# A change to a kernel

A Trainium2 kernel in Tile for eight cores. Each change is traced through the code before it is run; then its result is given, and at the end why.

## The reference

~~~python
import jax, jax.numpy as jnp
from jax import lax
import numpy as np
D_MODEL = 1024
BATCH = 1
SEQ = 1024
DEPTH = 1
MEM_LEN = 256
HEAD_DIM = 64
POOL_WINDOWS = (2, 4, 8, 16)
POOL_GROUPS = len(POOL_WINDOWS)
POOL_WIDTH = D_MODEL // 4
POOL_CH = POOL_WIDTH // POOL_GROUPS
SB_WIDTH = D_MODEL // 2
SB_HEADS = SB_WIDTH // HEAD_DIM
MEM_HEADS = 4
MEM_WIDTH = D_MODEL // 4
MEM_HEAD_DIM = MEM_WIDTH // MEM_HEADS
MIX_WIDTH = POOL_WIDTH + SB_WIDTH + MEM_WIDTH
IN_SPLITS = (POOL_WIDTH, POOL_WIDTH, SB_WIDTH, SB_WIDTH, SB_WIDTH, SB_WIDTH, MEM_WIDTH, MEM_WIDTH)
IN_WIDTH = sum(IN_SPLITS)
Q_BLOCK = 128
EPS = 1e-6
kernel_name = "hybrid_pool_stickbreak_memory_layer"
def rmsnorm(x, g):
    xf = x.astype(jnp.float32)
    y = xf * lax.rsqrt(jnp.mean(xf * xf, axis=-1, keepdims=True) + EPS)
    return (y * g.astype(jnp.float32)).astype(x.dtype)
def pool_mixer(u, pool_w, pool_scale):
    B, S, _ = u.shape
    uf = u.astype(jnp.float32).reshape(B, S, POOL_GROUPS, POOL_CH)
    csum = jnp.concatenate([jnp.zeros_like(uf[:, :1]), jnp.cumsum(uf, axis=1)], axis=1)
    t = jnp.arange(S)
    means = []
    for g, w in enumerate(POOL_WINDOWS):
        lo = jnp.maximum(t + 1 - w, 0)
        win_sum = csum[:, 1:, g] - csum[:, lo, g]
        count = (t + 1 - lo).astype(jnp.float32)
        means.append(win_sum / count[None, :, None])
    pooled = (jnp.stack(means, axis=2) - uf).astype(u.dtype)
    y = jnp.einsum('bsgc,gcd->bsgd', pooled, pool_w)
    return y.reshape(B, S, POOL_WIDTH) * pool_scale
def stick_breaking_attention(q, k, v):
    B, S, H, Dh = q.shape
    scale = Dh ** -0.5
    outs = []
    for i in range(S // Q_BLOCK):
        q0 = i * Q_BLOCK
        kv_len = q0 + Q_BLOCK
        qb = q[:, q0:kv_len]
        kb = k[:, :kv_len]
        vb = v[:, :kv_len]
        z = jnp.einsum('bqhd,bkhd->bhqk', qb, kb).astype(jnp.float32) * scale
        t_idx = q0 + jnp.arange(Q_BLOCK)
        s_idx = jnp.arange(kv_len)
        mask = s_idx[None, :] < t_idx[:, None]
        log_beta = jax.nn.log_sigmoid(z)
        log_1m_beta = jnp.where(mask, jax.nn.log_sigmoid(-z), 0.0)
        cum = jnp.cumsum(log_1m_beta, axis=-1)
        log_a = log_beta + cum[..., -1:] - cum
        a = jnp.where(mask, jnp.exp(log_a), 0.0)
        outs.append(jnp.einsum('bhqk,bkhd->bqhd', a.astype(v.dtype), vb))
    return jnp.concatenate(outs, axis=1)
def memory_attention(q, mem_k, mem_v, q_norm_g, k_norm_g):
    q = rmsnorm(q, q_norm_g)
    mem_k = rmsnorm(mem_k, k_norm_g)
    s = jnp.einsum('bqhd,bmhd->bhqm', q, mem_k).astype(jnp.float32) * (q.shape[-1] ** -0.5)
    p = jax.nn.softmax(s, axis=-1)
    return jnp.einsum('bhqm,bmhd->bqhd', p.astype(mem_v.dtype), mem_v)
def setup_float32(seed: int = 0) -> dict:
    key = jax.random.key(0)
    ks = jax.random.split(key, 12)
    f32 = jnp.float32
    x = jax.random.normal(ks[0], (BATCH, SEQ, D_MODEL), f32)
    mem = jax.random.normal(ks[1], (BATCH, MEM_LEN, D_MODEL), f32)
    norm_g = 1.0 + 0.02 * jax.random.normal(ks[2], (DEPTH, D_MODEL), f32)
    w_in = jax.random.normal(ks[3], (DEPTH, D_MODEL, IN_WIDTH), f32) * D_MODEL ** -0.5
    pool_w = jax.random.normal(ks[4], (DEPTH, POOL_GROUPS, POOL_CH, POOL_CH), f32) * POOL_CH ** -0.5
    pool_scale = 1.0 + 0.1 * jax.random.normal(ks[5], (DEPTH, POOL_WIDTH), f32)
    mem_norm_g = 1.0 + 0.02 * jax.random.normal(ks[6], (DEPTH, D_MODEL), f32)
    w_mem_kv = jax.random.normal(ks[7], (DEPTH, D_MODEL, 2 * MEM_WIDTH), f32) * D_MODEL ** -0.5
    q_norm_g = 1.0 + 0.02 * jax.random.normal(ks[8], (DEPTH, MEM_HEAD_DIM), f32)
    k_norm_g = 1.0 + 0.02 * jax.random.normal(ks[9], (DEPTH, MEM_HEAD_DIM), f32)
    w_out = jax.random.normal(ks[10], (DEPTH, MIX_WIDTH, D_MODEL), f32) * MIX_WIDTH ** -0.5
    return {"x": x, "mem": mem, "norm_g": norm_g, "w_in": w_in, "pool_w": pool_w,
            "pool_scale": pool_scale, "mem_norm_g": mem_norm_g, "w_mem_kv": w_mem_kv,
            "q_norm_g": q_norm_g, "k_norm_g": k_norm_g, "w_out": w_out}
def reference_float32(x, mem, norm_g, w_in, pool_w, pool_scale, mem_norm_g, w_mem_kv, q_norm_g, k_norm_g, w_out):
    B, S, _ = x.shape
    M = mem.shape[1]
    split_points = list(np.cumsum(IN_SPLITS)[:-1])
    for l in range(DEPTH):
        h = rmsnorm(x, norm_g[l])
        proj = jnp.einsum('bsd,de->bse', h, w_in[l])
        (pool_v, pool_gate, sb_q, sb_k, sb_v, sb_gate,
         mem_q, mem_gate) = jnp.split(proj, split_points, axis=-1)
        y_pool = pool_mixer(pool_v, pool_w[l], pool_scale[l]) * jax.nn.silu(pool_gate)
        heads = lambda t: t.reshape(B, S, SB_HEADS, HEAD_DIM)
        y_sb = stick_breaking_attention(heads(sb_q), heads(sb_k), heads(sb_v)).reshape(B, S, SB_WIDTH)
        y_sb = y_sb * jax.nn.silu(sb_gate)
        mkv = jnp.einsum('bmd,de->bme', rmsnorm(mem, mem_norm_g[l]), w_mem_kv[l])
        mem_k, mem_v = jnp.split(mkv, 2, axis=-1)
        mem_k = mem_k.reshape(B, M, MEM_HEADS, MEM_HEAD_DIM)
        mem_v = mem_v.reshape(B, M, MEM_HEADS, MEM_HEAD_DIM)
        y_mem = memory_attention(mem_q.reshape(B, S, MEM_HEADS, MEM_HEAD_DIM), mem_k, mem_v,
                                 q_norm_g[l], k_norm_g[l]).reshape(B, S, MEM_WIDTH)
        y_mem = y_mem * jax.nn.silu(mem_gate)
        mixed = jnp.concatenate([y_pool, y_sb, y_mem], axis=-1)
        x = x + jnp.einsum('bse,ed->bsd', mixed, w_out[l])
    return x
_drawn_inputs = setup_float32
def setup_float32(seed=0):
    import zlib
    import numpy as np
    out = dict(_drawn_inputs(seed))
    spreads = {}
    factors = {'norm_g': 5.183, 'mem_norm_g': 8.0, 'q_norm_g': 8.0, 'k_norm_g': 8.0}
    for name, (base, spread) in spreads.items():
        noise = np.random.default_rng([zlib.crc32(name.encode()), seed]).standard_normal(out[name].shape)
        drawn = base * np.exp(spread * noise) if base else spread * noise
        out[name] = __import__('jax').numpy.asarray(drawn.astype(out[name].dtype))
    for name, factor in factors.items():
        out[name] = (out[name] * factor).astype(out[name].dtype)
    return out
def setup_inputs():
    return {k: jnp.asarray(v).astype(jnp.bfloat16) for k, v in setup_float32(0).items()}
def reference(**inputs):
    out = reference_float32(**{k: v.astype(jnp.float32) for k, v in inputs.items()})
    return jax.tree.map(lambda v: v.astype(jnp.bfloat16), out)
~~~

## The kernel

This version passes the check below.

~~~python
import concourse.bass as bass
from concourse import mybir
from concourse.libnrt import PhysicalAddress, get_dma_mask_from_physical, logical_to_physical_core_id
BF = mybir.dt.bfloat16
F16 = mybir.dt.float16
F32 = mybir.dt.float32
ALU = mybir.AluOpType
ACT = mybir.ActivationFunctionType
EPS = 1e-6
GROUPS = [list(range(8))]
ENG = mybir.EngineType
LO, HI = slice(0, 64), slice(64, 128)
def input_shard_spec():
    return {}
def kernel(tc, ins, outs):
    nc = tc.nc
    x = ins["x"][0]
    mem = ins["mem"][0]
    w_in = ins["w_in"][0]
    w_kv = ins["w_mem_kv"][0]
    w_out = ins["w_out"][0]
    out = outs[0][0]
    with (
        tc.sbuf_pool(name="sb", bufs=1) as P,
        tc.psum_pool(name="ps", bufs=1) as PS,
        tc.manual_schedule(engines={ENG.Activation, ENG.PE, ENG.DVE, ENG.Pool, ENG.SP}),
    ):
        V, G, A, T = nc.vector, nc.gpsimd, nc.scalar, nc.tensor
        def psum(tag, shape=(128, 512), dt=F32):
            return PS.tile(list(shape), dt, name=tag, tag=tag, bufs={"z": 4, "p": 1, "o": 1, "y": 2}[tag])
        A.preload_act_table_set("natural_log_exp_and_others")
        xT = P.tile([128, 2, 8, 512], BF, name="xT")
        rows = P.tile([19, 128], BF, name="rows")
        dummy = P.tile([128, 512], BF, name="dummy")
        V.memset(dummy[:], 0.0)
        V.memset(rows[:], 0.0)
        nc.sync.dma_start_transpose(out=xT[:, 0, :, 0:256], in_=x[0:256, :])
        nc.sync.dma_start(out=rows[8:16], in_=ins["mem_norm_g"][0].rearrange("(c p) -> c p", p=128))
        nc.sync.dma_start(out=rows[16:17, 0:64], in_=ins["q_norm_g"][:, :])
        nc.sync.dma_start_transpose(out=xT[:, 0, :, 256:512], in_=x[256:512, :])
        A.dma_start(out=rows[0:8], in_=ins["norm_g"][0].rearrange("(c p) -> c p", p=128))
        epst = P.tile([128, 1], F32, name="epst")
        V.memset(epst[:], EPS)
        pid = nc.partition_id()
        g4 = pid % 4
        hf = pid // 4
        w_r = w_in.rearrange("(c p) e -> p c e", p=128)
        wA = P.tile([128, 4, 8, 64], BF, name="wA")
        def load_wA(j):
            A.dma_start(out=wA[:, j], in_=w_r[:, :, bass.ds(pid * 64 + (512, 1024, 2048, 1536)[j], 64)])
        load_wA(0)
        load_wA(1)
        for b in range(2):
            nc.sync.dma_start_transpose(out=xT[:, 1, :, b * 256:(b + 1) * 256], in_=x[512 + b * 256:768 + b * 256, :])
        ones = P.tile([128, 128], BF, name="ones")
        G.memset(ones[:], 1.0 / 1024)
        idm = P.tile([128, 128], BF, name="idm")
        G.memset(idm[:], 1.0)
        ident = P.tile([128, 128], BF, name="ident")
        G.affine_select(out=ident[:], in_=idm[:], pattern=[[-1, 128]], compare_op=ALU.is_equal, fill=0.0, base=0, channel_multiplier=1)
        n8 = P.tile([128, 128], F16, name="n8")
        G.memset(n8[:], -8.0)
        tri = P.tile([128, 128], F16, name="tri")
        G.affine_select(out=tri[:], in_=n8[:], pattern=[[-1, 128]], compare_op=ALU.is_ge, fill=0.0, base=0, channel_multiplier=1)
        m01 = P.tile([128, 128], F16, name="m01")
        o16 = P.tile([128, 128], F16, name="o16")
        G.memset(o16[:], 1.0)
        G.affine_select(out=m01[:], in_=o16[:], pattern=[[1, 128]], compare_op=ALU.is_gt, fill=0.0, base=0, channel_multiplier=-1)
        zer = P.tile([128, 128], BF, name="zer")
        G.memset(zer[:], 0.0)
        nmask = P.tile([128, 128], BF, name="nmask")
        G.affine_select(out=nmask[:], in_=zer[:], pattern=[[1, 128]], compare_op=ALU.is_gt, fill=-1e30, base=0, channel_multiplier=-1)
        id16 = P.tile([128, 128], F16, name="id16")
        G.tensor_copy(id16[:], ident[:])
        ones64 = P.tile([128, 64], BF, name="ones64")
        G.memset(ones64[:], 1.0 / 64)
        sp = [P.tile([128, 512], F16, name=f"sp{i}") for i in range(12)]
        Tt = {i: P.tile([128, 512], F16, name=f"T{i}") for i in (0, 1, 4, 5, 6, 7, 8, 9)}
        G.memset(sp[3][:, 256:384], 0.0)
        G.memset(Tt[1][:, 128:256], 0.0)
        G.memset(sp[11][:, 256:384], 0.0)
        G.memset(Tt[9][:, 128:256], 0.0)
        G.memset(Tt[8][:, 0:128], 0.0)
        val = P.tile([128, 8], F32, name="val")
        eye8 = P.tile([128, 2, 4, 8], F32, name="eye8")
        G.memset(eye8[:], 0.0)
        for c in range(3):
            G.memset(eye8[:, :, c + 1:4, c:c + 1], 1.0)
        G.memset(eye8[:, 1, :, 3:4], 1.0)
        G.memset(eye8[:, 1, :, 5:6], 512.0)
        for g in range(4):
            G.memset(eye8[:, :, g, 4:5], 0.5 ** (g + 1))
            G.memset(eye8[:, :, g, 6:7], 2.0 ** (g + 1))
        fix = P.tile([128, 16], F32, name="fix")
        G.iota(fix[:], pattern=[[1, 16]], base=1, channel_multiplier=0, allow_small_or_imprecise_dtypes=True)
        W = [P.tile([128, 1056], F16, name=f"W{i}") for i in range(4)]
        for w in W[0:3]:
            G.memset(w[HI, 528:1056], 0.0)
        every = P.tile([128, 2, 8, 512], BF, name="every")
        pd = psum("y")
        def warm(n):
            for i in range(n):
                T.matmul(pd[:], lhsT=dummy[:, 0:128], rhs=dummy[:], start=True, stop=True)
        warm(6)
        pc = psum("p", (128, 8), BF)
        T.transpose(pc[:, 0:8], rows[0:8], ident[0:8, 0:8])
        gc = P.tile([128, 16], BF, name="gc")
        V.tensor_copy(gc[:, 0:8], pc[:])
        warm(5)
        gcb = lambda lo: gc[:, lo:lo + 8].unsqueeze(2).broadcast_to([128, 8, 64])
        gA = P.tile([128, 8, 4, 64], F16, name="gA")
        gB = P.tile([128, 8, 4, 64], F16, name="gB")
        gM = P.tile([128, 8, 2, 64], F16, name="gM")
        def rsqrt(dst, src, bias=EPS):
            A.activation(dst, src, ACT.Ln, bias=epst[:] if bias else 0.0)
            A.activation(dst, dst, ACT.Exp, scale=-0.5)
        R = P.tile([128, 2, 512], F32, name="R")
        sq = P.tile([128, 2, 8, 512], BF, name="sq")
        sqa = P.tile([128, 4, 512], BF, name="sqa")
        qk = P.tile([128, 2, 512], F16, name="qk")
        kq = P.tile([128, 2, 512], F16, name="kq")
        GV = P.tile([128, 2, 2, 256], F16, name="GV")
        Vr = P.tile([128, 8, 64], F16, name="Vr")
        def qk_mm(i, p, cs):
            for c in range(8):
                T.matmul(p[:, cs], lhsT=gA[:, c, 0:2].rearrange("p a b -> p (a b)"), rhs=xT[:, i, c, cs], start=(c == 0), stop=(c == 7))
        def kq_copy(i):
            V.tensor_copy(kq[LO, i], qk[HI, i])
            V.tensor_copy(kq[HI, i], qk[LO, i])
        def gv_mm(i, j, p):
            for c in range(8):
                for hh, s in ((LO, 0), (HI, 256)):
                    T.matmul(p[hh], lhsT=gA[:, c, 2 + j], rhs=xT[:, i, c, s:s + 256], start=(c == 0), stop=(c == 7))
        def gv_evac(i, j, p, halves=((LO, 0), (HI, 256))):
            for hh, s in halves:
                V.tensor_tensor(GV[hh, i, j], p[hh], R[hh, i, s:s + 256], ALU.mult)
        def vtrans_mm(i, tag):
            pv = psum(tag, (128, 2, 2, 64), F16)
            for b in range(2):
                T.transpose(pv[:, b].rearrange("p h c -> p (h c)"), GV[:, i, 1, b * 128:(b + 1) * 128], id16[:])
            return pv
        def vtrans_evac(pv, i):
            V.tensor_copy(Vr[:, i * 4:(i + 1) * 4].rearrange("p (h b) c -> p b h c", h=2), pv[:])
        def slot(Q, j):
            return (0 if Q == 0 else 4) + j
        def col0(Q, j):
            return max(0, j - 4 * Q) * 128
        def zpair(Q, j, stop):
            pzs = []
            for jj in (j, j + 1):
                pz = psum("z")
                c0 = col0(Q, jj)
                ks = slice((jj % 4) * 128, (jj % 4) * 128 + 128)
                hh = HI if jj % 2 else LO
                kt, qt = (qk, kq) if jj % 2 else (kq, qk)
                T.matmul(pz[:, c0:512], lhsT=kt[hh, jj // 4, ks], rhs=qt[hh, Q, c0:512], start=True, stop=stop)
                pzs.append(pz)
            return pzs
        carry = [dict(), dict()]
        def sums(Q, j):
            s, c0, top = slot(Q, j), col0(Q, j), 4 * Q + 3
            if j >= 4 * Q:
                V.tensor_tensor(sp[s][:, c0:c0 + 128], sp[s][:, c0:c0 + 128], m01[:], ALU.mult)
            if j == top:
                carry[Q][j] = None
            elif j == top - 1:
                carry[Q][j] = sp[slot(Q, top)]
            if 1 <= j <= top - 1:
                t = Tt[slot(Q, j - 1)]
                V.tensor_tensor(t[:, c0:512], carry[Q][j][:, c0:512], sp[s][:, c0:512], ALU.add)
                carry[Q][j - 1] = t
        def pass1(Q, j):
            pzs = zpair(Q, j, True)
            for jj in (j + 1, j):
                s, c0 = slot(Q, jj), col0(Q, jj)
                A.activation(sp[s][:, c0:512], pzs[jj - j][:, c0:512], ACT.Softplus, scale=0.125)
        def stat_mm(rhs, order, tag):
            p = psum(tag, (128, rhs.shape[-1]))
            for c in order:
                T.matmul(p[:], lhsT=ones[:], rhs=rhs[:, c], start=(c == order[0]), stop=(c == order[-1]))
            return p
        bs = [slice(0, 256), slice(256, 512)]
        pq0 = psum("y")
        A.activation(sq[:, 0, 0:4, bs[0]], xT[:, 0, 0:4, bs[0]], ACT.Square)
        V.tensor_tensor(sq[:, 0, 4:8, bs[0]], xT[:, 0, 4:8, bs[0]], xT[:, 0, 4:8, bs[0]], ALU.mult)
        A.dma_start(out=rows[17:18, 0:64], in_=ins["k_norm_g"][:, :])
        A.dma_start(out=rows[18:19, 64:128], in_=ins["pool_scale"][:, bass.ds(g4 * 64, 64)])
        load_wA(2)
        load_wA(3)
        G.tensor_copy(val[:], eye8[:].rearrange("p a b c -> p (a b) c")[:, bass.ds(pid, 1), :].rearrange("p a b -> p (a b)"))
        G.tensor_scalar(out=fix[:], in0=fix[:], scalar1=val[:, 5:6], scalar2=val[:, 6:7], op0=ALU.add, op1=ALU.min)
        V.tensor_tensor(gA[:, :, 0], wA[:, 0], gcb(0), ALU.mult)
        V.tensor_tensor(gA[:, :, 1], wA[:, 1], gcb(0), ALU.mult)
        qk_mm(0, pq0, bs[0])
        V.tensor_tensor(sqa[:, :, bs[0]], sq[:, 0, 0:4, bs[0]], sq[:, 0, 4:8, bs[0]], ALU.add)
        A.activation(sq[:, 0, 0:4, bs[1]], xT[:, 0, 0:4, bs[1]], ACT.Square)
        V.tensor_tensor(sq[:, 0, 4:8, bs[1]], xT[:, 0, 4:8, bs[1]], xT[:, 0, 4:8, bs[1]], ALU.mult)
        G.tensor_tensor(gA[:, :, 2], wA[:, 2], gcb(0), ALU.mult)
        p = stat_mm(sqa[:, :, bs[0]], (0, 1, 2, 3), "p")
        rsqrt(R[:, 0, bs[0]], p[:])
        V.tensor_tensor(sqa[:, :, bs[1]], sq[:, 0, 0:4, bs[1]], sq[:, 0, 4:8, bs[1]], ALU.add)
        qk_mm(0, pq0, bs[1])
        p = stat_mm(sqa[:, :, bs[1]], (0, 1, 2, 3), "z")
        rsqrt(R[:, 0, bs[1]], p[:])
        V.tensor_tensor(gA[:, :, 3], wA[:, 3], gcb(0), ALU.mult)
        wB = P.tile([128, 4, 8, 64], BF, name="wB")
        for j, off in enumerate((2560, 0, 2816, 256)):
            nc.sync.dma_start(out=wB[:, j], in_=w_r[:, :, bass.ds(g4 * 64 + off, 64)])
        memT = P.tile([128, 8, 256], BF, name="memT")
        nc.sync.dma_start_transpose(out=memT[:], in_=mem[:, :])
        wM = P.tile([128, 2, 8, 64], BF, name="wM")
        wkv_r = w_kv.rearrange("(c p) e -> p c e", p=128)
        for j in range(2):
            nc.sync.dma_start(out=wM[:, j], in_=wkv_r[:, :, bass.ds(g4 * 64 + j * 256, 64)])
        pw = P.tile([128, 64], BF, name="pw")
        nc.sync.dma_start(out=pw[HI, :], in_=ins["pool_w"][0].rearrange("g c d -> (g c) d")[bass.ds(g4 * 64, 64)])
        woM = P.tile([128, 4, 1024], BF, name="woM")
        woS = P.tile([128, 4, 1024], BF, name="woS")
        xres = P.tile([128, 2, 512], BF, name="xres")
        nc.sync.dma_start(out=woS[LO], in_=w_out[256:512].rearrange("(i p) d -> p i d", p=64))
        nc.sync.dma_start(out=woS[HI], in_=w_out[512:768].rearrange("(i p) d -> p i d", p=64))
        nc.sync.dma_start(out=woM[HI], in_=w_out[0:256].rearrange("(i p) d -> p i d", p=64))
        nc.sync.dma_start(out=woM[LO], in_=w_out[768:1024].rearrange("(i p) d -> p i d", p=64))
        x_r = x.rearrange("(q r) d -> r q d", q=2)
        for ch, hh in ((0, LO), (1, HI)):
            nc.sync.dma_start(out=xres[hh], in_=x_r[bass.ds(pid * 64, 64), :, ch * 512:(ch + 1) * 512])
        for j in range(4):
            G.tensor_tensor(gB[:, :, j], wB[:, j], gcb(0), ALU.mult)
        V.tensor_tensor(qk[:, 0], pq0[:], R[:, 0], ALU.mult)
        pg0 = psum("o")
        for j in range(2):
            gv_mm(0, j, pg0[:, j * 256:(j + 1) * 256])
        pq1 = psum("y")
        for b in range(2):
            A.activation(sq[:, 1, 0:4, bs[b]], xT[:, 1, 0:4, bs[b]], ACT.Square)
        for b in range(2):
            V.tensor_tensor(sq[:, 1, 4:8, bs[b]], xT[:, 1, 4:8, bs[b]], xT[:, 1, 4:8, bs[b]], ALU.mult)
            V.tensor_tensor(sqa[:, :, bs[b]], sq[:, 1, 0:4, bs[b]], sq[:, 1, 4:8, bs[b]], ALU.add)
            if b == 0:
                kq_copy(0)
                qk_mm(1, pq1, bs[0])
            else:
                pcx = psum("y", (128, 20), BF)
                T.transpose(pcx[:, 0:19], rows[0:19], ident[0:19, 0:19])
                qk_mm(1, pq1, bs[1])
            p = stat_mm(sqa[:, :, bs[b]], (0, 1, 2, 3), "pz"[b])
            rsqrt(R[:, 1, bs[b]], p[:])
        for j in range(2):
            gv_evac(0, j, pg0[:, j * 256:(j + 1) * 256])
        psc = P.tile([128, 3], F32, name="psc")
        V.tensor_copy(gc[:, 8:16], pcx[:, 8:16])
        V.tensor_copy(psc[:], pcx[:, 16:19])
        qgf = P.tile([64, 1], F32, name="qgf")
        V.scalar_tensor_tensor(out=qgf[:], in0=psc[LO, 0:1], scalar=0.125, in1=psc[LO, 1:2], op0=ALU.mult, op1=ALU.mult)
        for j in range(2):
            G.tensor_tensor(gM[:, :, j], wM[:, j], gcb(8), ALU.mult)
        A.preload_act_table_set("softplus")
        pass1(0, 2)
        pass1(0, 0)
        V.tensor_tensor(qk[:, 1], pq1[:], R[:, 1], ALU.mult)
        kq_copy(1)
        pg1 = psum("o", (128, 256))
        gv_mm(1, 0, pg1)
        Rh = P.tile([128, 512], F32, name="Rh")
        A.copy(Rh[:], R[:, bass.ds(hf, 1), :].rearrange("p a b -> p (a b)"))
        def half(c):
            return xT[:, bass.ds(hf, 1), c, :].rearrange("p a b -> p (a b)")
        def gw(g, c, j):
            return g[:, c, j:j + 2].rearrange("p a b -> p (a b)")
        p1 = psum("p")
        for c in range(8):
            T.matmul(p1[:], lhsT=gw(gB, c, 0), rhs=half(c), start=(c == 0), stop=(c == 7))
        pass1(1, 6)
        pv0 = vtrans_mm(0, "y")
        gv_evac(1, 0, pg1)
        V.reciprocal(fix[:], fix[:])
        V.tensor_scalar(out=fix[:], in0=fix[:], scalar1=val[:, 6:7], scalar2=None, op0=ALU.mult)
        msq = P.tile([128, 8, 256], BF, name="msq")
        V.tensor_tensor(msq[:, 0:4], memT[:, 0:4], memT[:, 0:4], ALU.mult)
        G.tensor_tensor(msq[:, 4:8], memT[:, 4:8], memT[:, 4:8], ALU.mult)
        msa = P.tile([128, 4, 256], BF, name="msa")
        G.tensor_tensor(msa[:], msq[:, 0:4], msq[:, 4:8], ALU.add)
        pw2 = P.tile([128, 2, 64], F16, name="pw2")
        V.tensor_scalar(out=pw2[HI, 0], in0=pw[HI], scalar1=val[HI, 4:5], scalar2=None, op0=ALU.mult)
        V.tensor_scalar(out=pw2[HI, 1], in0=pw[HI], scalar1=-1.0, scalar2=None, op0=ALU.mult)
        for j in (3, 2, 1, 0):
            sums(0, j)
        th = P.tile([128, 2, 256], F16, name="th")
        pass1(1, 4)
        A.activation(th[:], GV[:, :, 0], ACT.Softplus, scale=-1.0)
        U = P.tile([128, 528], F16, name="U")
        mq = P.tile([64, 512], F16, name="mq")
        V.tensor_tensor(U[HI, 16:528], p1[HI], Rh[HI], ALU.mult)
        V.tensor_tensor(mq[:], p1[LO], Rh[LO], ALU.mult)
        vtrans_evac(pv0, 0)
        p3 = psum("y", (128, 16))
        for c in range(8):
            T.matmul(p3[HI], lhsT=gB[:, c, 1], rhs=xT[:, 0, c, 496:512], start=(c == 0), stop=(c == 7))
        V.scalar_tensor_tensor(out=U[HI, 0:16], in0=p3[HI], scalar=val[HI, 3:4], in1=R[HI, 0, 496:512], op0=ALU.mult, op1=ALU.mult)
        G.tensor_tensor(W[0][HI, 1:528], U[HI, 1:528], U[HI, 0:527], ALU.add)
        mqs = P.tile([64, 512], BF, name="mqs")
        p2 = psum("o")
        for c in range(8):
            T.matmul(p2[:], lhsT=gw(gB, c, 2), rhs=half(c), start=(c == 0), stop=(c == 7))
            if c == 3:
                pass1(1, 2)
        sums(1, 7)
        sums(1, 6)
        sums(1, 5)
        pass1(1, 0)
        gt = P.tile([128, 512], F16, name="gt")
        V.tensor_tensor(gt[:], p2[:], Rh[:], ALU.mult)
        sums(1, 4)
        tg = P.tile([128, 512], F16, name="tg")
        V.tensor_tensor(mqs[:], mq[:], mq[:], ALU.mult)
        for n in (1, 2, 3):
            sh = 2 ** n
            lo = 2 * sh - 1
            on = (g4 + (4 - n)) // 4
            G.tensor_tensor(W[n][HI, lo:528], W[n - 1][HI, bass.ds(528 - on * (528 - (sh - 1)), 528 - lo)], W[n - 1][HI, lo:528], ALU.add)
        G.tensor_tensor(W[3][HI, 16:32], W[3][HI, 16:32], fix[HI], ALU.mult)
        sums(1, 3)
        qq = P.tile([64, 512], F16, name="qq")
        V.tensor_scalar(out=qq[:], in0=mq[:], scalar1=qgf[:], scalar2=None, op0=ALU.mult)
        pk = psum("y", (128, 256))
        for c in range(8):
            T.matmul(pk[:], lhsT=gw(gM, c, 0), rhs=memT[:, c], start=(c == 0), stop=(c == 7))
        mks = P.tile([64, 256], BF, name="mks")
        A.activation(mks[:], pk[LO], ACT.Square)
        A.activation(tg[:], gt[:], ACT.Softplus, scale=-1.0)
        pmr = psum("p", (128, 256))
        for c in range(4):
            T.matmul(pmr[:], lhsT=ones[:], rhs=msa[:, c], start=(c == 0), stop=(c == 3))
        mst = P.tile([128, 260], F32, name="mst")
        A.activation(mst[:, 0:256], pmr[:], ACT.Identity, bias=epst[:])
        A.preload_act_table_set("natural_log_exp_and_others")
        pst = psum("o", (128, 260))
        T.matmul(pst[LO, 0:256], lhsT=ones64[LO], rhs=mks[:], start=True, stop=True)
        pg1 = psum("y", (128, 256))
        gv_mm(1, 1, pg1)
        for n in range(4):
            T.matmul(pst[:, 256 + n:257 + n], lhsT=mqs[:, n * 128:(n + 1) * 128], rhs=ones64[LO, 0:1], start=True, stop=True)
        V.scalar_tensor_tensor(out=mst[LO, 0:256], in0=mst[LO, 0:256], scalar=EPS, in1=pst[LO, 0:256], op0=ALU.mult, op1=ALU.add)
        V.tensor_scalar(out=mst[:, 256:260], in0=pst[:, 256:260], scalar1=EPS, scalar2=None, op0=ALU.add)
        sums(1, 2)
        sums(1, 1)
        sums(1, 0)
        gate = P.tile([128, 2, 256], F16, name="gate")
        aw = [P.tile([128, 512], F16, name=f"aw{i}") for i in range(12)]
        def pass2_mm(Q, j):
            pzs = zpair(Q, j, False)
            for jj in (j, j + 1):
                if jj >= 4 * Q:
                    c0 = col0(Q, jj)
                    T.matmul(pzs[jj - j][:, c0:c0 + 128], lhsT=ident[:], rhs=nmask[:], start=False, stop=False)
            for jj in (j, j + 1):
                s, c0 = slot(Q, jj), col0(Q, jj)
                T.matmul(pzs[jj - j][:, c0:512], lhsT=tri[:], rhs=sp[s][:, c0:512], start=False, stop=(carry[Q][jj] is None))
            for jj in (j, j + 1):
                if carry[Q][jj] is not None:
                    c1 = col0(Q, jj + 1)
                    T.matmul(pzs[jj - j][:, c1:512], lhsT=n8[:], rhs=carry[Q][jj][:, c1:512], start=False, stop=True)
            return pzs
        def pass2_exp(Q, j, pzs):
            for jj in (j, j + 1):
                s, c0 = slot(Q, jj), col0(Q, jj)
                A.activation(aw[s][:, c0:512], pzs[jj - j][:, c0:512], ACT.Exp, scale=0.125)
        def pvmm(Q, j, po):
            s, c0 = slot(Q, j), col0(Q, j)
            if c0 < 256:
                T.matmul(po[LO, c0:256], lhsT=Vr[:, j], rhs=aw[s][:, c0:256], start=(j == 0), stop=(j == 4 * Q + 1))
            c0 = max(c0, 256)
            T.matmul(po[HI, c0 - 256:256], lhsT=Vr[:, j], rhs=aw[s][:, c0:512], start=(j == 0), stop=(j == 4 * Q + 3))
        mpr = P.tile([128, 8, 64], F16, name="mpr")
        sbr = P.tile([128, 2, 12, 64], F16, name="sbr")
        sb = P.tile([64, 2, 512], F16, name="sbo")
        MP = P.tile([128, 512], F16, name="MP")
        with tc.collective(replica_groups=GROUPS, shared_outs=[mpr[:], sbr[:], every[:]], sems=8) as cc:
            s_mem, s_pool, s_sa, s_sb, *s_g = cc.sems
            def alltoall(dst, src, sem):
                return cc.remote_dma_broadcast_einops(dst, src.rearrange("p (s f) -> p s f", s=8), remote_sem=sem, rearrange="R p S f -> S p R f")
            def send_mp(hh, sem):
                cc.wait_inc(sem, alltoall(mpr[hh], MP[hh], sem), acquire=[mpr[hh]])
            def send_sb(Q, po, sem):
                for hh, lo in ((LO, 0), (HI, 256)):
                    V.tensor_tensor(sb[:, Q, lo:lo + 256], po[hh], gate[hh, Q], ALU.mult)
                inc = alltoall(sbr[LO, Q, 4:12], sb[:, Q], sem)
                inc += alltoall(sbr[HI, Q, 0:8], sb[:, Q], sem)
                cc.wait_inc(sem, inc, acquire=[sbr[:, Q]])
            z00 = pass2_mm(0, 0)
            rsqrt(mst[:], mst[:], 0)
            rq = mst[:, 256:260]
            kv = P.tile([128, 256], F16, name="kv")
            V.tensor_tensor(kv[:], mst[:, 0:256], pk[:], ALU.mult)
            pass2_exp(0, 0, z00)
            A.activation(th[:], th[:], ACT.Exp, scale=-1.0)
            G.tensor_tensor(gate[:], th[:], GV[:, :, 0], ALU.mult)
            z02 = pass2_mm(0, 2)
            pass2_exp(0, 2, z02)
            pT = P.tile([128, 2, 512], F16, name="pT")
            mx = P.tile([128, 4], F32, name="mx")
            mb = P.tile([128, 4], F32, name="mb")
            sm = P.tile([128, 4], F32, name="sm")
            rs = P.tile([128, 4], F32, name="rs")
            pe = P.tile([128, 4, 256], F16, name="pe")
            pn = P.tile([128, 4, 256], F16, name="pn")
            def scores(b2, tag):
                pss = psum(tag, (128, 2, 256))
                for b in range(2):
                    qb = slice((b2 * 2 + b) * 128, (b2 * 2 + b + 1) * 128)
                    T.matmul(pss[:, b], lhsT=qq[:, qb], rhs=kv[LO], start=True, stop=True)
                s2 = slice(b2 * 2, b2 * 2 + 2)
                V.tensor_reduce(out=mx[:, s2], in_=pss[:], axis=mybir.AxisListType.X, op=ALU.max, negate=True)
                V.tensor_tensor(mb[:, s2], mx[:, s2], rq[:, s2], ALU.mult)
                return pss
            def score_exp(b2, pss):
                for b in range(2):
                    n = b2 * 2 + b
                    A.activation(pe[:, n], pss[:, b], ACT.Exp, scale=rq[:, n:n + 1], bias=mb[:, n:n + 1], accum_out=sm[:, n:n + 1])
            def softmax(b2):
                s2 = slice(b2 * 2, b2 * 2 + 2)
                V.reciprocal(rs[:, s2], sm[:, s2])
                for b in range(2):
                    n = b2 * 2 + b
                    V.tensor_scalar(out=pn[:, n], in0=pe[:, n], scalar1=rs[:, n:n + 1], scalar2=None, op0=ALU.mult)
            def ptrans(b2, tag):
                ptp = psum(tag, (128, 2, 256), F16)
                for mc in range(2):
                    for b in range(2):
                        T.transpose(ptp[:, mc, b * 128:(b + 1) * 128], pn[:, b2 * 2 + b, mc * 128:(mc + 1) * 128], id16[:])
                V.tensor_copy(pT[:, :, b2 * 256:(b2 + 1) * 256], ptp[:])
            gv_evac(1, 1, pg1, [(LO, 0)])
            pss0 = scores(0, "p")
            pss1 = scores(1, "y")
            gv_evac(1, 1, pg1, [(HI, 256)])
            score_exp(0, pss0)
            score_exp(1, pss1)
            z10 = pass2_mm(1, 0)
            A.activation(tg[:], tg[:], ACT.Exp, scale=-1.0)
            gMP = P.tile([128, 512], F16, name="gMP")
            G.tensor_tensor(gMP[:], tg[:], gt[:], ALU.mult)
            softmax(0)
            po = psum("o", (128, 256))
            for j in range(4):
                pvmm(0, j, po)
            send_sb(0, po, s_sa)
            pv1 = vtrans_mm(1, "y")
            vtrans_evac(pv1, 1)
            pass2_exp(1, 0, z10)
            softmax(1)
            z12 = pass2_mm(1, 2)
            pass2_exp(1, 2, z12)
            ptrans(0, "p")
            pmv = psum("y", (128, 2, 64), F16)
            for b in range(2):
                T.transpose(pmv[:, b], kv[HI, b * 128:(b + 1) * 128], id16[HI, HI])
            MV = P.tile([128, 2, 64], F16, name="MV")
            ptrans(1, "y")
            V.tensor_copy(MV[:], pmv[:])
            pp = psum("p")
            T.matmul(pp[HI], lhsT=pw2[HI, 0], rhs=W[3][HI, 16:528], start=True, stop=False)
            T.matmul(pp[HI], lhsT=pw2[HI, 1], rhs=U[HI, 16:528], start=False, stop=True)
            V.scalar_tensor_tensor(out=MP[HI], in0=pp[HI], scalar=psc[HI, 2:3], in1=gMP[HI], op0=ALU.mult, op1=ALU.mult)
            send_mp(HI, s_pool)
            pmo = psum("y", (64, 512))
            for mc in range(2):
                T.matmul(pmo[:], lhsT=MV[:, mc], rhs=pT[:, mc], start=(mc == 0), stop=(mc == 1))
            V.tensor_tensor(MP[LO], pmo[:], gMP[LO], ALU.mult)
            send_mp(LO, s_mem)
            z14 = pass2_mm(1, 4)
            pass2_exp(1, 4, z14)
            z16 = pass2_mm(1, 6)
            pass2_exp(1, 6, z16)
            def heads(pieces, src, wo, start, stop):
                for y, c, w in pieces:
                    for i in range(4):
                        for ch, hh in ((0, LO), (1, HI)):
                            T.matmul(y[hh], lhsT=src(i), rhs=wo[:, i, ch * 512 + c:ch * 512 + c + w], start=(start and i == 0), stop=(stop and i == 3))
            po1 = psum("o", (128, 256))
            for j in range(6):
                pvmm(1, j, po1)
            ya = [(psum("y", (128, 256)), n * 256, 256) for n in range(2)]
            heads(ya[0:1], lambda i: sbr[:, 0, 4 + i], woS, True, False)
            for j in (6, 7):
                pvmm(1, j, po1)
            send_sb(1, po1, s_sb)
            heads(ya[1:2], lambda i: sbr[:, 0, 4 + i], woS, True, False)
            heads(ya, lambda i: mpr[:, i], woM, False, True)
            yb = [(psum("z", (128, 256)), n * 256, 256) for n in range(2)]
            heads(yb, lambda i: mpr[:, 4 + i], woM, True, False)
            heads(yb, lambda i: sbr[:, 1, 4 + i], woS, False, True)
            pieces = [(Q, *ys[n], s_g[Q * 2 + n]) for Q, ys in ((0, ya), (1, yb)) for n in range(2)]
            for Q, y, c, w, sem in pieces:
                V.tensor_tensor(every[:, Q, 0, c:c + w], y[:], xres[:, Q, c:c + w], ALU.add)
            for arm in tc.SwitchCoreId([ENG.Pool, ENG.SP, ENG.Activation]):
                rank = arm.logical % 8
                node = arm.node_id_4
                phys = [logical_to_physical_core_id(arm.logical - rank + r, node, trn_type="TRN2") for r in range(8)]
                if rank == 0:
                    for ch, hh, eng in ((0, LO, nc.sync), (1, HI, nc.scalar)):
                        eng.dma_start(out=out[0:64, ch * 512:(ch + 1) * 512], in_=every[hh, 0, 0])
                for Q, y, c, w, sem in pieces:
                    if rank:
                        pa = PhysicalAddress.from_phys(phys[0], node_id=node)
                        cc.remote_dma(
                            every[:, Q, rank, c:c + w], every[:, Q, 0, c:c + w], remote_sem=sem, pid=pa.pnc, routing_id=pa.rid,
                            dma_engine_mask=get_dma_mask_from_physical(phys[rank], phys[0]),
                        )
                    else:
                        inc = sum(bin(get_dma_mask_from_physical(phys[r], phys[0])).count("1") for r in range(1, 8))
                        cc.wait_inc(sem, inc, acquire=[every[:, Q, 1 - Q:8, c:c + w]])
                        for ch, hh, eng in ((0, LO, nc.sync), (1, HI, nc.scalar)):
                            eng.dma_start(
                                out=out[64 + Q * 448:(Q + 1) * 512, ch * 512 + c:ch * 512 + c + w].rearrange("(s r) d -> r s d", s=7 + Q),
                                in_=every[hh, Q, 1 - Q:8, c:c + w],
                            )
~~~

## The check

Each version is built for the chip and then run in the instruction-level simulator with its race detector on. The run must end, and the outputs must be finite and agree with the reference within bounds. A version can fail by a data race, a semaphore race, a deadlock, NaN or inf, wrong values, a read of memory that it has not written, or a refusal by the build. The simulator fills memory that was never written with NaN and refuses most reads of bytes that still belong to an earlier tile. Tile gives a tile its slot at its first write; tiles of one tag take their slots in the order in which the code first writes them, while other ready work may be reordered; a deadlock over slots is found when the kernel is built. The race detector takes semaphore waits and drains, with what follows from them, as order. Queue order serves between TensorE's matmuls and transposes, except in the row-tile case below; on another engine it does not order a compute instruction's write after an earlier compute instruction's read, whatever the distance. It also counts as data races, when nothing orders them, two engines on one PSUM bank and 32-partition quadrant, reads included; two matmuls from different row tiles of one tiling mode into one bank and quadrant; and two Pool instructions in which different Q7 cores both read or both write the same 16 partitions, the cores being counted from each operand's start partition. A wait on an engine's compute instruction covers its earlier compute instructions. Most reads of SBUF or PSUM bytes last written under another tensor's name are refused, padding included.

## Change 1, to the kernel above

~~~diff
--- before.py
+++ after.py
@@ -250,6 +250,7 @@
         psc = P.tile([128, 3], F32, name="psc")
         V.tensor_copy(gc[:, 8:16], pcx[:, 8:16])
         V.tensor_copy(psc[:], pcx[:, 16:19])
+        V.memset(psc[LO, 2:3], 1.0)
         qgf = P.tile([64, 1], F32, name="qgf")
         V.scalar_tensor_tensor(out=qgf[:], in0=psc[LO, 0:1], scalar=0.125, in1=psc[LO, 1:2], op0=ALU.mult, op1=ALU.mult)
         for j in range(2):
@@ -350,7 +351,7 @@
         def pass2_mm(Q, j):
             pzs = zpair(Q, j, False)
             for jj in (j, j + 1):
-                if jj >= 4 * Q:
+                if Q and jj >= 6:
                     c0 = col0(Q, jj)
                     T.matmul(pzs[jj - j][:, c0:c0 + 128], lhsT=ident[:], rhs=nmask[:], start=False, stop=False)
             for jj in (j, j + 1):
@@ -365,6 +366,14 @@
             for jj in (j, j + 1):
                 s, c0 = slot(Q, jj), col0(Q, jj)
                 A.activation(aw[s][:, c0:512], pzs[jj - j][:, c0:512], ACT.Exp, scale=0.125)
+            for jj in (j, j + 1):
+                s, c0 = slot(Q, jj), col0(Q, jj)
+                if 4 * Q <= jj < 6:
+                    d = aw[s][:, c0:c0 + 128]
+                    if Q:
+                        V.tensor_tensor(d, d, m01[:], ALU.min)
+                    else:
+                        G.affine_select(out=d, in_=d, pattern=[[1, 128]], compare_op=ALU.is_gt, fill=0.0, base=0, channel_multiplier=-1)
         def pvmm(Q, j, po):
             s, c0 = slot(Q, j), col0(Q, j)
             if c0 < 256:
@@ -375,12 +384,10 @@
         sbr = P.tile([128, 2, 12, 64], F16, name="sbr")
         sb = P.tile([64, 2, 512], F16, name="sbo")
         MP = P.tile([128, 512], F16, name="MP")
-        with tc.collective(replica_groups=GROUPS, shared_outs=[mpr[:], sbr[:], every[:]], sems=8) as cc:
-            s_mem, s_pool, s_sa, s_sb, *s_g = cc.sems
+        with tc.collective(replica_groups=GROUPS, shared_outs=[mpr[:], sbr[:], every[:]], sems=7) as cc:
+            s_mem, s_sa, s_sb, *s_g = cc.sems
             def alltoall(dst, src, sem):
                 return cc.remote_dma_broadcast_einops(dst, src.rearrange("p (s f) -> p s f", s=8), remote_sem=sem, rearrange="R p S f -> S p R f")
-            def send_mp(hh, sem):
-                cc.wait_inc(sem, alltoall(mpr[hh], MP[hh], sem), acquire=[mpr[hh]])
             def send_sb(Q, po, sem):
                 for hh, lo in ((LO, 0), (HI, 256)):
                     V.tensor_tensor(sb[:, Q, lo:lo + 256], po[hh], gate[hh, Q], ALU.mult)
@@ -457,16 +464,12 @@
             MV = P.tile([128, 2, 64], F16, name="MV")
             ptrans(1, "y")
             V.tensor_copy(MV[:], pmv[:])
-            pp = psum("p")
-            T.matmul(pp[HI], lhsT=pw2[HI, 0], rhs=W[3][HI, 16:528], start=True, stop=False)
-            T.matmul(pp[HI], lhsT=pw2[HI, 1], rhs=U[HI, 16:528], start=False, stop=True)
-            V.scalar_tensor_tensor(out=MP[HI], in0=pp[HI], scalar=psc[HI, 2:3], in1=gMP[HI], op0=ALU.mult, op1=ALU.mult)
-            send_mp(HI, s_pool)
-            pmo = psum("y", (64, 512))
-            for mc in range(2):
-                T.matmul(pmo[:], lhsT=MV[:, mc], rhs=pT[:, mc], start=(mc == 0), stop=(mc == 1))
-            V.tensor_tensor(MP[LO], pmo[:], gMP[LO], ALU.mult)
-            send_mp(LO, s_mem)
+            pm = psum("p")
+            for mc, w in ((0, W[3]), (1, U)):
+                T.matmul(pm[HI], lhsT=pw2[HI, mc], rhs=w[HI, 16:528], start=(mc == 0), stop=(mc == 1))
+                T.matmul(pm[LO], lhsT=MV[:, mc], rhs=pT[:, mc], start=(mc == 0), stop=(mc == 1))
+            V.scalar_tensor_tensor(out=MP[:], in0=pm[:], scalar=psc[:, 2:3], in1=gMP[:], op0=ALU.mult, op1=ALU.mult)
+            cc.wait_inc(s_mem, alltoall(mpr[:], MP[:], s_mem), acquire=[mpr[:]])
             z14 = pass2_mm(1, 4)
             pass2_exp(1, 4, z14)
             z16 = pass2_mm(1, 6)
~~~

### Trace

1. The hunks, in order.
- `V.memset(psc[LO, 2:3], 1.0)`: SBUF tile `psc`, partitions 0 to 63, column 2.
- `pass2_mm`: the `ident`/`nmask` matmul now runs only for `Q and jj >= 6`. It touches tag "z" banks.
- `pass2_exp`: a mask after the exponent, in place on `aw[s][:, c0:c0+128]`. It runs on Pool for Q=0 and on VectorE with `m01` for Q=1.
- `sems=7`: `s_pool` and `send_mp` are gone.
- `pp` and `pmo` become one tile `pm` (tag "p"). There is one `scalar_tensor_tensor` into `MP[:]` and one `alltoall` on `s_mem`. One allocation of tag "y" is gone.

2. `psc`. `V.tensor_copy(psc[:], pcx[:, 16:19])` writes all 128 partitions and 3 columns. Column 2 comes from row 18, whose `rows[18:19, 64:128]` is loaded from `pool_scale` and whose first 64 entries stay 0 from `V.memset(rows[:], 0.0)`. The low half of column 2 was therefore 0, and the memset makes it 1.0.
- Could the copy land after the memset? Both write the same bytes of one tile, and Tile tracks write-after-write and places the waits.
- `qgf` reads columns 0 and 1 only, and `psc[HI, 2]` keeps the pool scale. This closes.

3. Mask coverage.
- Q=0: `4*Q <= jj < 6` takes jj = 0, 1, 2, 3 with `c0` = 0, 128, 256, 384. All four diagonal blocks are masked after the exponent, and `Q and ...` is false, so none is masked before it.
- Q=1, jj = 0 to 3: neither branch runs, and these are full blocks.
- jj = 4, 5: `c0` = 0, 128, slots 8 and 9, masked after.
- jj = 6, 7: `nmask` before, and no later mask.
- Every diagonal block is masked exactly once.

4. Mask direction. `affine_select` with `pattern=[[1, 128]]`, `channel_multiplier=-1` and `is_gt` keeps f - p > 0, so a query beyond the key. This is how `m01` was built, and the reference wants s < t. Each `d` starts at its own `c0`, so f counts from the diagonal corner. This closes.

5. Accumulation flags without the `nmask` matmul. `zpair(Q, j, False)` starts the group. The `tri` matmul has `stop=(carry is None)`, and the `n8` matmul stops the others. For Q=0, j=2, jj=3: carry is None, so `tri` stops the group. For jj=2, `carry[0][2]` is `sp[3]` and `n8` over columns 384:512 stops it. The dropped matmul had `stop=False`, so no group loses its end.

6. What does the exponent give at a masked place now? `tri[p, k]` is -8 for p >= k, so the block adds -8 times the sum of `sp` over keys from k on. `sums` has multiplied the diagonal `sp` by `m01`, so for k >= q those entries are 0, and later blocks add 0 there as well. The exponent is then the bare score, q·k/8.
- With `norm_g` scaled by 5.183 the projections have a deviation near 5, so q·k over 64 terms has one near 215, and the score near 27.
- fp16 overflows above about exp(11.1), and fp32 above exp(88). Among thousands of masked entries, `aw` certainly receives inf in fp16 before the mask.

7. Does that inf travel on?
- For Q=1, `V.tensor_tensor(d, d, m01[:], ALU.min)` gives min(inf, 0) = 0. A product would have given NaN, but `min` does not.
- For Q=0, the select replaces the entry by 0.0 without arithmetic.
- At kept places the weight is at most 1 apart from the rounding of `sp`, so `min(a, 1)` changes it only by removing a small excess.
- NaN would need inf - inf or 0·inf, and neither is formed before the mask.
- The check asks for finite outputs. Whether an intermediate inf in `aw` is itself refused is not printed in the kernel or the check's description of the run, though the failure list names it "on the way". This remains a real risk.

8. Does any reader see `aw` before the mask? Apart from the in-place masks, `pvmm` is the only reader. `pvmm(0, j, po)` comes after both `pass2_exp(0, ...)` calls, and `pvmm(1, 4)` comes after `pass2_exp(1, 4, z14)`. The in-place write is traced before the matmul on the same tile, so Tile orders activation, mask, matmul.

9. Legality of the masks.
- `affine_select` on Pool reads and writes SBUF fp16, as the construction of `m01` did. No PSUM is involved.
- Input and output start at partition 0, so each Q7 core stays on its own 16 partitions, also against the neighbouring `gate` product, which starts at 0.
- The `min` has two SBUF inputs, both starting in quadrant 0, so the quadrant hang described by the Trainium skill's "VectorE: DVE Perf Modes" does not arise.

10. Queue cycles. The Pool select waits on the Exp of Q=0. ScalarE's following Exp of `th` needs nothing from Pool, and the `gate` product comes after. VectorE's `min` for slots 8 and 9 waits on `pass2_exp(1, 4)`, whose `z14` is issued by TensorE after `pm`. The `MP` instruction stands before `min` on VectorE. No edge runs backwards.

11. The `pm` bank. The order is HI start, LO start, HI stop, LO stop in one bank. Does the second start wipe the first group? "PSUM — Partial Sum Buffer" says a starting matmul clears bits over the bank times the quadrants it writes. HI is quadrants 2 and 3, LO is 0 and 1, so the groups are independent.
- Row tiles: HI uses contraction rows 64 to 127, LO uses all 128, and they never write the same quadrant. No collision closes against the row-tile rule.

12. Shapes. `MV[:, mc]` is [128, 64] with `pT[:, mc]` [128, 512], giving 64 by 512. `pw2[HI, mc]` with `W[3]` or `U` columns 16:528 also gives 64 by 512. The output row is 512 fp32, one bank. The pairing `((0, W[3]), (1, U))` matches the old lines.

13. Slots. Tag "p" has one buffer. Its previous tile, `ptp` of `ptrans(0, "p")`, is read out by `V.tensor_copy(pT...)` before `pm`. Tag "y" goes `pmv`, `ptp`, then `ya[0]`, `ya[1]`. Both older tiles are copied out (`pT`, `MV`) before `ya`, so removing `pmo` closes no cycle.

14. `scalar_tensor_tensor` reads one PSUM tensor (`pm`), `gMP` in SBUF, and the scalar `psc[:, 2:3]`, all from partition 0. The low half is `pm * 1.0 * gMP`, equal to the old `tensor_tensor`. All of `gMP` is written by `G.tensor_tensor(gMP[:], tg[:], gt[:])`.

15. Semaphores. Seven unpack into `s_mem`, `s_sa`, `s_sb` and four in `s_g`; `s_g[Q * 2 + n]` reaches index 3. One send and one `wait_inc` use `s_mem`, with the increment returned by the same call. `acquire=[mpr[:]]` covers both `heads` reads of `mpr`, which are all 128 partitions. The send reads `MP[:]`, fully written by one instruction. The body of `remote_dma_broadcast_einops` is not printed; source [128, 8, 64] and destination [128, 8, 64] agree.

16. Weighing. Masking, flags, banks, slots and semaphores all close. The riskiest new access is `pvmm` on blocks that held inf, and it is closed by `ALU.min` against `m01` and by the select's `fill=0.0`. The remaining danger is a run that objects to inf within `aw` itself, which the printed lines do not establish. The forecast is a pass, with E as the main alternative.

Verdict before the run: it passes the check (chance of passing: 69 in 100).

### Result

The version produced NaN or inf.

~~~text
concourse.bass_interp.WorkerFailure: Worker process crashed during simulation: 1 (exit code 1), 2 (exit code 1), 3 (exit code 1), 4 (exit code 1), 5 (exit code 1), 6 (exit code 1), 7 (exit code 1), 8 (exit code 1)
Worker 1 raised bass_rust.NonfiniteError: dt.float32@z_589_set:[[512, 128], [1, 512]]_acted has 5 nonfinite elements, 0.00762939453125%
(The other workers' errors are in this exception's `raised`, and on stderr.)
~~~

## Trying a fix

Steps 6 and 7 found it: `z_589` is a "z" bank, `acted` its `ACT.Exp` result in fp32, and 5 of 128 x 512 elements overflowed before any mask. `if Q and jj >= 6:` exposed them. Diagonal scores must be capped before the exponent, keeping the later mask.

~~~diff
--- before.py
+++ after.py
@@ -366,4 +366,7 @@
             for jj in (j, j + 1):
                 s, c0 = slot(Q, jj), col0(Q, jj)
+                if 4 * Q <= jj < 6:
+                    zd = pzs[jj - j][:, c0:c0 + 128]
+                    V.tensor_scalar(out=zd, in0=zd, scalar1=8.0, scalar2=None, op0=ALU.min)
                 A.activation(aw[s][:, c0:512], pzs[jj - j][:, c0:512], ACT.Exp, scale=0.125)
             for jj in (j, j + 1):
~~~

A cap of 8.0 times the scale 0.125 bounds a masked exponential by e, so fp32 and fp16 stay finite, and the later masks give 0. Kept log weights are at most about 0, so the cap leaves them alone. The new VectorE access to PSUM follows the matmuls and precedes ScalarE, which Tile orders, with no backward edge. The merged `pm` groups, not yet reached, are the main remaining risk. Chance of passing: 88 in 100.

The patched version passed the check.

The run confirms that capping the six diagonal blocks before the exponent removes the nonfinite values, and that the merged `pm` groups and seven semaphores pass behind it; the patched version was not run on a chip. This cures the fault that the check reports: the exponent in those blocks stays at or below 1, so no inf is formed. The kept weights and the zeros that the later masks give stay as they were. It costs six VectorE instructions, and each `ACT.Exp` there now also waits for VectorE. The condition on the `nmask` matmul is the other place to mend.

## Why change 1 failed

The deciding rule comes from the message and the check's failure list, which names "NaN or inf" without limiting it to the outputs: a nonfinite activation result fails, even as an intermediate. Before the change, the -1e30 of `nmask` made these exponentials 0.

On a chip only the checker objects: `affine_select` with `fill=0.0` and `ALU.min` against 0 replace the inf before `pvmm` reads it (not run).

The trace in hindsight. Step 6 reached the bare score, its deviation near 27 and the float32 limit of exp(88). It then turned to fp16 and did not count the float32 tail: 88.7 / 27 ≈ 3.3 deviations over a block's 8,256 masked entries gives a few per block.

Step 7's "The check asks for finite outputs" is true but is not the whole check. The words "on the way", which step 7 quotes from the failure list, do not stand in it as printed. The forecast rested on the view that only an inf reaching an output or becoming NaN counts. Step 16 weighed the rest as a remaining danger and forecast a pass.

That fp16 inf in `aw` is refused was not shown; the message counts float32 elements, and the patched version forms neither. Step 7's finding that the masks discard the inf agrees with the code, but it answers a chip question, not the checker's. The closings of the steps on flags, banks, slots and semaphores agree with the passing run.

To carry over. When a mask moves from before an exponential to after it, bound the unmasked argument over all masked entries, tails included, against the float32 limit near 88.7 and, where the result is stored in fp16, against fp16's limit near 11.1. This check rejects a nonfinite activation result even if a later select or `min` discards it.
